# A change to a kernel

A Trainium2 kernel in Tile for eight cores. Each change is traced through the code before it is run; then its result is given, and at the end why.

## The inputs

From the reference program:

~~~python
D_MODEL = 1024
BATCH = 1
SEQ = 1024
DEPTH = 2
N_MIXERS = 2
N_LRU = (DEPTH + 1) // 2
N_FOX = DEPTH // 2
D_RNN = D_MODEL
LRU_BLOCKS = 16
LRU_BLOCK_DIM = D_RNN // LRU_BLOCKS
CONV_WIDTH = 4
LRU_C = 8.0
N_HEADS = 16
HEAD_DIM = D_MODEL // N_HEADS
Q_BLOCK = 128
D_FF = 4 * D_MODEL
EPS = 1e-6
NEG_INF = -1e30
kernel_name = "hawk_fox_interleaved_trunk"
_drawn_inputs = setup_float32
def setup_float32(seed: int = 0) -> dict:
    key = jax.random.key(0)
    ks = jax.random.split(key, 20)
    f32 = jnp.float32
    nrm = lambda k, shape, fan_in: jax.random.normal(k, shape, f32) * (fan_in ** -0.5)
    a0 = jax.random.uniform(ks[12], (N_LRU, D_RNN), f32, minval=0.9, maxval=0.999)
    return {
        "x": jax.random.normal(ks[0], (BATCH, SEQ, D_MODEL), f32),
        "mix_norm": 1.0 + 0.02 * jax.random.normal(ks[1], (DEPTH, D_MODEL), f32),
        "mlp_norm": 1.0 + 0.02 * jax.random.normal(ks[2], (DEPTH, D_MODEL), f32),
        "mlp_w1": nrm(ks[3], (DEPTH, D_MODEL, D_FF), D_MODEL),
        "mlp_w2": nrm(ks[4], (DEPTH, D_FF, D_MODEL), D_FF),
        "lru_w_in": nrm(ks[5], (N_LRU, D_MODEL, 2 * D_RNN), D_MODEL),
        "lru_conv_w": nrm(ks[6], (N_LRU, CONV_WIDTH, D_RNN), CONV_WIDTH),
        "lru_conv_b": 0.02 * jax.random.normal(ks[7], (N_LRU, D_RNN), f32),
        "lru_w_r": nrm(ks[8], (N_LRU, LRU_BLOCKS, LRU_BLOCK_DIM, LRU_BLOCK_DIM), LRU_BLOCK_DIM),
        "lru_b_r": 0.1 * jax.random.normal(ks[9], (N_LRU, LRU_BLOCKS, LRU_BLOCK_DIM), f32),
        "lru_w_i": nrm(ks[10], (N_LRU, LRU_BLOCKS, LRU_BLOCK_DIM, LRU_BLOCK_DIM), LRU_BLOCK_DIM),
        "lru_b_i": 0.1 * jax.random.normal(ks[11], (N_LRU, LRU_BLOCKS, LRU_BLOCK_DIM), f32),
        "lru_lambda": jnp.log(a0) - jnp.log1p(-a0),
        "lru_w_out": nrm(ks[13], (N_LRU, D_RNN, D_MODEL), D_RNN),
        "fox_w_in": nrm(ks[14], (N_FOX, D_MODEL, 3 * D_MODEL + N_HEADS), D_MODEL),
        "fox_b_f": jax.random.uniform(ks[15], (N_FOX, N_HEADS), f32, minval=1.0, maxval=6.0),
        "fox_q_gain": 1.0 + 0.02 * jax.random.normal(ks[16], (N_FOX, HEAD_DIM), f32),
        "fox_k_gain": 1.0 + 0.02 * jax.random.normal(ks[17], (N_FOX, HEAD_DIM), f32),
        "fox_w_out": nrm(ks[18], (N_FOX, D_MODEL, D_MODEL), D_MODEL),
    }
def setup_float32(seed=0):
    import zlib
    import numpy as np
    out = dict(_drawn_inputs(seed))
    spreads = {}
    factors = {'mix_norm': 4.195,
     'lru_b_r': 5.683,
     'lru_b_i': 3.745,
     'fox_q_gain': 8.0,
     'fox_k_gain': 8.0,
     'mlp_norm': 3.873}
    for name, (base, spread) in spreads.items():
        noise = np.random.default_rng([zlib.crc32(name.encode()), seed]).standard_normal(out[name].shape)
        drawn = base * np.exp(spread * noise) if base else spread * noise
        out[name] = __import__('jax').numpy.asarray(drawn.astype(out[name].dtype))
    for name, factor in factors.items():
        out[name] = (out[name] * factor).astype(out[name].dtype)
    return out
def setup_inputs():
    return {k: jnp.asarray(v).astype(jnp.bfloat16) for k, v in setup_float32(0).items()}
~~~

## The kernel

This version passes the check below. Lines that stand in the diff are not repeated here, as marked.

~~~python
import numpy as np
import ml_dtypes
import concourse.bass as bass
import concourse.tile as tile
from concourse import mybir
BF = mybir.dt.bfloat16
F32 = mybir.dt.float32
AF = mybir.ActivationFunctionType
OP = mybir.AluOpType
AX = mybir.AxisListType
P = 128
S = 1024
CHUNKS = ((0, 256), (256, 768), (768, 1024))
ALL8 = ("core_a", "core_b", "hbm")
GROUPS = [list(range(8))]
def input_shard_spec():
    return {
        "x": (None, None, ALL8),
        "mix_norm": (None, ALL8),
        "mlp_norm": (None, ALL8),
        "mlp_w1": (None, None, ALL8),
        "mlp_w2": (None, ALL8, None),
        "lru_conv_w": (None, None, ALL8),
        "lru_conv_b": (None, ALL8),
        "lru_w_r": (None, ALL8, None, None),
        "lru_b_r": (None, ALL8, None),
        "lru_w_i": (None, ALL8, None, None),
        "lru_b_i": (None, ALL8, None),
        "lru_lambda": (None, ALL8),
        "lru_w_out": (None, None, ALL8),
        "fox_b_f": (None, ALL8),
        "fox_w_out": (None, None, ALL8),
    }
def _consts():
    i = np.arange(P)
    ident = np.eye(P)
    blk = (i[:, None] // 64 == i[None, :] // 64).astype(np.float64)
    msk = np.where(i[None, :] > i[:, None], -1e30, 0.0)
    c = np.concatenate([ident, blk, msk], 1).astype(ml_dtypes.bfloat16)
    u = (i[:, None] <= i[None, :]).astype(np.float32)
    return c, u
def kernel(tc: tile.TileContext, ins: dict, outs: list) -> None:
    nc = tc.nc
    PE, V, A, G = nc.tensor, nc.vector, nc.scalar, nc.gpsimd
    out = outs[0][0]
    cdat, udat = _consts()
    cdram = nc.inline_tensor(cdat, name="cconst")
    udram = nc.inline_tensor(udat, name="uconst")
    x = ins["x"][0]
    with (
# ... lines 51 to 61 stand in the diff
            nc.sync.dma_start(out=xr[:, a:e, :], in_=xsrc[:, a:e, :])
        cc_t = wp.tile([P, 3 * P], BF, name="cc_t")
        nc.scalar.dma_start(out=cc_t[:], in_=cdram[:, :])
        ident, blkones, msk = cc_t[:, 0:P], cc_t[:, P:2 * P], cc_t[:, 2 * P:3 * P]
        vr0 = wp.tile([4, P], BF, name="vr0")
        G.dma_start(out=vr0[0:2, :], in_=ins["mix_norm"][:, :])
        G.dma_start(out=vr0[2:4, :], in_=ins["mlp_norm"][:, :])
        pid_s = nc.sync.partition_id()
        w_in = wp.tile([P, 8, 2, P], BF, name="w_in")
        wi = ins["lru_w_in"][0].rearrange("(k p) c -> p k c", p=P)
        nc.sync.dma_start(out=w_in[:, :, 1, :], in_=wi[:, :, bass.ds(pid_s * P + 1024, P)])
        nc.sync.dma_start(out=w_in[:, :, 0, :], in_=wi[:, :, bass.ds(pid_s * P, P)])
        vrow = wp.tile([32, P], BF, name="vrow")
        V.memset(vrow[:], 0.0)
        nc.sync.dma_start(out=vrow[0:4, :], in_=ins["lru_conv_w"][0])
        nc.sync.dma_start(out=vrow[4:5, :], in_=ins["lru_conv_b"][:, :])
        nc.sync.dma_start(out=vrow[5:6, :], in_=ins["lru_b_r"].rearrange("a b c -> a (b c)"))
        nc.sync.dma_start(out=vrow[6:7, :], in_=ins["lru_b_i"].rearrange("a b c -> a (b c)"))
        nc.sync.dma_start(out=vrow[7:8, :], in_=ins["lru_lambda"][:, :])
        for t in range(2):
            nc.sync.dma_start(out=vrow[8:9, t * 64:t * 64 + 64], in_=ins["fox_q_gain"][:, :])
            nc.sync.dma_start(out=vrow[9:10, t * 64:t * 64 + 64], in_=ins["fox_k_gain"][:, :])
        wri = wp.tile([P, 2, P], BF, name="wri")
        V.memset(wri[:], 0.0)
        for j, nm in enumerate(["lru_w_r", "lru_w_i"]):
            for t in range(2):
                G.dma_start(out=wri[t * 64:t * 64 + 64, j, t * 64:t * 64 + 64], in_=ins[nm][0, t])
        ut = wp.tile([P, P], F32, name="ut")
        bfb = wp.tile([P, 2], BF, name="bfb")
        lw_out = wp.tile([P, 8, P], BF, name="lw_out")
        w1 = [wp.tile([P, 8, 512], BF, name=f"w1_{l}") for l in range(2)]
        w2 = [wp.tile([P, 4, 1024], BF, name=f"w2_{l}") for l in range(2)]
        fq = wp.tile([P, 8, 2, P], BF, name="fq")
        fv = wp.tile([P, 8, 130], BF, name="fv")
        fw_out = wp.tile([P, 8, P], BF, name="fw_out")
        ut = wp.tile([P, P], F32, name="ut")
        bfb = wp.tile([P, 2], BF, name="bfb")
# ... lines 99 to 115 stand in the diff
            ld(ut[:], udram[:, :])
            ld(bfb[:], ins["fox_b_f"][0:1, :].to_broadcast((P, 2)))
# ... lines 118 to 132 stand in the diff
        V.memset(onec[:], 1.0)
        onesb = wp.tile([P, P], BF, name="onesb")
        V.memset(onesb[:], 1.0)
        onesf = wp.tile([P, P], F32, name="onesf")
        V.memset(onesf[:], 1.0)
        meanb = wp.tile([8, P], BF, name="meanb")
        V.memset(meanb[:], 2.0 ** -10)
        col = wp.tile([P, 16], F32, name="col")
        dcol = wp.tile([P, 8], F32, name="dcol")
        gcol = wp.tile([P, 4], F32, name="gcol")
        diag = wp.tile([P, 4, P], BF, name="diag")
        def cl(i):
            return col[:, i:i + 1]
        g_mix, g_mlp = [gcol[:, i:i + 1] for i in (0, 1)], [gcol[:, i:i + 1] for i in (2, 3)]
        convb = cl(4)
        br2, bi2, gq, gk = (dcol[:, i:i + 1] for i in range(4))
        Lh, nLh, L1 = (dcol[:, i:i + 1] for i in (5, 6, 7))
        def softplus_neg(dst, src, shape):
            n1 = ap.tile(shape, F32, tag="sp1", name="sp1")
            n2 = ap.tile(shape, F32, tag="sp2", name="sp2")
            V.tensor_scalar(out=n1[:], in0=src, scalar1=-1.0, scalar2=None, op0=OP.mult)
            V.tensor_tensor(out=n1[:], in0=n1[:], in1=src, op=OP.min)
            A.activation(out=n1[:], in_=n1[:], func=AF.Exp)
            A.activation(out=n1[:], in_=n1[:], func=AF.Ln, bias=onec[:])
            V.tensor_scalar(out=n2[:], in0=src, scalar1=0.0, scalar2=None, op0=OP.min)
            V.tensor_tensor(out=dst, in0=n1[:], in1=n2[:], op=OP.subtract)
        def params0():
            cps = mm_ps([P, 4], BF)
            PE.transpose(out=cps[:], in_=vr0[:], identity=ident[0:4, 0:4])
            V.tensor_copy(out=gcol[:], in_=cps[:])
        def params1():
            cps = mm_ps([P, 32], BF)
            PE.transpose(out=cps[:], in_=vrow[:], identity=ident[0:32, 0:32])
            V.tensor_copy(out=col[:], in_=cps[:, 0:16])
            for k in range(4):
                V.tensor_scalar(out=diag[:, k, :], in0=ident, scalar1=cl(k), scalar2=None, op0=OP.mult)
            V.tensor_scalar(out=dcol[:, 0:2], in0=col[:, 5:7], scalar1=0.5, scalar2=None, op0=OP.mult)
            V.tensor_scalar(out=dcol[:, 2:3], in0=cl(8), scalar1=125.0, scalar2=None, op0=OP.mult)
            V.tensor_scalar(out=dcol[:, 3:4], in0=cl(9), scalar1=1000.0, scalar2=None, op0=OP.mult)
            softplus_neg(dcol[:, 4:5], cl(7), [P, 1])
            V.tensor_scalar(out=dcol[:, 5:6], in0=dcol[:, 4:5], scalar1=-4.0, scalar2=None, op0=OP.mult)
            V.tensor_scalar(out=dcol[:, 6:7], in0=dcol[:, 4:5], scalar1=4.0, scalar2=None, op0=OP.mult)
            V.tensor_scalar(out=dcol[:, 7:8], in0=dcol[:, 4:5], scalar1=-8.0, scalar2=None, op0=OP.mult)
        bufY = bp.tile([P, 8, S], BF, name="bufY")
        bufX = bp.tile([P, 8, S], BF, name="bufX")
        bufG = bp.tile([P, 8, 8, P], BF, name="bufG")
        ssb = [bp.tile([8, S], BF, name=f"ssb{i}") for i in range(4)]
        res = bp.tile([P, S], F32, name="res")
        xb = bp.tile([P, 3 + S], BF, name="xb")
        hs = bp.tile([P, S], F32, name="hs")
        qA = bp.tile([P, S], BF, name="qA")
        qB = bp.tile([P, S], BF, name="qB")
        kA = bp.tile([P, S], BF, name="kA")
        kB = bp.tile([P, S], BF, name="kB")
# ... lines 187 to 207 stand in the diff
        ) as cc:
            sem_i = [0]
            def send(dst, src, acquire, **pat):
                sem = cc.sems[sem_i[0]]
                sem_i[0] += 1
                inc = cc.remote_dma_broadcast_einops(dst, src, remote_sem=sem, **pat)
                cc.wait_inc(sem, inc, acquire=[acquire])
            def allgather(buf, src, c):
                send(buf[:, :, csl(c)], src, buf[:, :, csl(c)], repeat="R p f -> S p R f")
            def send_xg(c, g):
                W = width(c)
# ... lines 219 to 228 stand in the diff
                PE.matmul(ps[:, 0:W], lhsT=onesb[:, 0:1], rhs=sq[:, 0:W], start=True, stop=True)
# ... lines 230 to 235 stand in the diff
                PE.matmul(pb[:, 0:W], lhsT=onesb[0:8, :], rhs=ssb[i][:, csl(c)], start=True, stop=True)
                r = ft()
                A.activation(out=r[:, 0:W], in_=pb[:, 0:W], func=AF.Ln, scale=1.0 / 1024, bias=epsc[:])
# ... lines 239 to 268 stand in the diff
                    PE.matmul(pb[:], lhsT=onesb[0:8, :], rhs=ssb[0][:, sl], start=True, stop=True)
                    A.activation(out=rb0[:, sl], in_=pb[:], func=AF.Ln, scale=1.0 / 1024, bias=epsc[:])
                    A.activation(out=rb0[:, sl], in_=rb0[:, sl], func=AF.Exp, scale=-0.5)
# ... lines 272 to 346 stand in the diff
                                      start=m == 0, stop=m == 3)
                    if (s0 // n) % 2:
# ... lines 349 to 355 stand in the diff
                ps = mm_ps()
                for R in range(8):
                    PE.matmul(ps[:, 0:W], lhsT=ident, rhs=bufY[:, R, csl(c)], start=R == 0, stop=R == 7)
                V.tensor_tensor(out=ps[:, 0:W], in0=ps[:, 0:W], in1=r2, op=OP.mult)
# ... lines 360 to 367 stand in the diff
                nb, b0 = W // P, a0 // P
                pcol = mm_ps([P, 4])
                for j in range(nb):
# ... lines 371 to 378 stand in the diff
                    b = b0 + j
                    ps = mm_ps([P, 130])
                    for k in range(8):
                        PE.matmul(ps[:], lhsT=bufX[:, k, b * P:(b + 1) * P], rhs=fv[:, k, :], start=k == 0, stop=k == 7)
                    V.scalar_tensor_tensor(out=fl[:, :, j], in0=ps[:, P:P + 2], scalar=rc[:, j:j + 1],
                                           in1=bfb[:], op0=OP.mult, op1=OP.add)
                    V.tensor_scalar(out=vt[:, b, :].rearrange("p (t c) -> p t c", t=2)[:, :, 0:64],
                                    in0=ps[:, 0:P].rearrange("p (t c) -> p t c", t=2),
# ... lines 387 to 398 stand in the diff
                    rr = ft()[:, 0:W]
                    A.activation(out=rr, in_=p2[:, 0:W], func=AF.Ln, bias=epsc[:])
                    A.activation(out=rr, in_=rr, func=AF.Exp, scale=-0.5)
                    for t, lo in ((tA, 0), (tB, 64)):
# ... lines 403 to 408 stand in the diff
                pcum = mm_ps([P, 2, nb])
                PE.matmul(pcum[:], lhsT=ut[:], rhs=lf[:], start=True, stop=False)
                PE.matmul(pcum[:], lhsT=onesf[:], rhs=lfp[:, :, b0:b0 + nb], start=False, stop=True)
                csp = ap.tile([P, 2, nb, 4], BF, tag="csp", name="csp")
                cr = ap.tile([P, 2, nb], F32, tag="cr", name="cr")
                V.memset(csp[:, :, :, 0], 1.0)
                V.tensor_copy(out=csp[:, :, :, 1], in_=pcum[:])
                V.tensor_tensor(out=cr[:], in0=pcum[:], in1=csp[:, :, :, 1], op=OP.subtract)
# ... lines 417 to 422 stand in the diff
                        PE.transpose(out=pa[lo:lo + 4, j * P:(j + 1) * P], in_=csp[:, t, j, :], identity=ident)
                V.tensor_copy(out=kA[64:68, csl(c)], in_=pa[64:68, 0:W])
# ... lines 425 to 430 stand in the diff
                nb, b0 = W // P, a0 // P
                npc = (e0 + 511) // 512
# ... lines 433 to 440 stand in the diff
                        for pc, c0 in enumerate(range(0, n, 512)):
                            c1 = min(c0 + 512, n)
                            s = mm_ps()
                            d1 = min(c1, n - P)
                            if d1 > c0:
                                PE.matmul(s[:, 0:d1 - c0], lhsT=ql, rhs=k[0:K, c0:d1], start=True, stop=True)
                            if c1 == n:
                                sd = s[:, d1 - c0:n - c0]
                                PE.matmul(sd, lhsT=ql, rhs=k[0:K, n - P:n], start=True, stop=False)
# ... lines 450 to 469 stand in the diff
                    dg = kb >= b0
                    d0 = off + P if dg else off
                    for hp in range(0, 2, pair):
                        st = mm_ps([P, pair, W])
                        pT = ap.tile([P, pair, W], BF, tag="pT", bufs=4, name="pT")
                        for i, (q, k, K, lo, t) in enumerate(heads[hp:hp + pair]):
                            kk = k[0:K, kb * P:(kb + 1) * P]
                            if dg:
                                PE.matmul(st[:, i, off:off + P], lhsT=kk, rhs=q[0:K, q0:q0 + P], start=True, stop=False)
                                PE.matmul(st[:, i, off:off + P], lhsT=msk, rhs=ident, start=False, stop=True)
# ... lines 480 to 517 stand in the diff
                lambda c: mix1_in(c),
                lambda c: fox_qkv(c),
                lambda c: attn(c),
                lambda c: proj(c, fw_out, g_mlp[1], 3),
# ... lines 522 to 530 stand in the diff
~~~

## The check

Each version is built for the chip and then run in the instruction-level simulator with its race detector on. The run must end, and the outputs must be finite and agree with the reference within bounds. A version can fail by a data race, a semaphore race, a deadlock, NaN or inf, wrong values, a read of memory that it has not written, or a refusal by the build. The simulator fills memory that was never written with NaN and refuses most reads of bytes that still belong to an earlier tile. Tile gives a tile its slot at its first write; tiles of one tag take their slots in the order in which the code first writes them, while other ready work may be reordered; a deadlock over slots is found when the kernel is built.

## Change 1, to the kernel above

~~~diff
--- before.py
+++ after.py
@@ -51,11 +51,11 @@
         tc.sbuf_pool(name="w", bufs=1) as wp,
         tc.sbuf_pool(name="big", bufs=1) as bp,
         tc.sbuf_pool(name="act", bufs=2) as ap,
-        tc.psum_pool(name="ps", bufs=6) as pp,
+        tc.psum_pool(name="ps", bufs=4) as pp,
         tc.psum_pool(name="ps2", bufs=1) as pp2,
     ):
-        def mm_ps(shape=None, dt=F32):
-            return pp.tile(shape or [P, 512], dt, tag="mm", name="mm")
+        def mm_ps(shape=None, dt=F32, tag="mm"):
+            return pp.tile(shape or [P, 512], dt, tag=tag, name="mm", bufs=2 if tag == "mlp" else 4)
         xr = bp.tile([P, 8, P], BF, name="xr")
         xsrc = x.rearrange("(b p) c -> p b c", p=P)
         for (a, e) in ((0, 2), (2, 8)):
@@ -99,17 +99,24 @@
         fw = ins["fox_w_in"][0].rearrange("(k p) c -> p k c", p=P)
         def ld(dst, src):
             nc.sync.dma_start(out=dst, in_=src)
+        def gate(ap_):
+            G.memset(ap_, 0.0)
         def load_lw():
+            gate(lw_out[0:1, 0, 0:1])
             ld(lw_out[:], ins["lru_w_out"][0].rearrange("(k p) c -> p k c", p=P))
         def load_w1(l):
             src = ins["mlp_w1"][l].rearrange("(k p) c -> p k c", p=P)
+            gate(w1[l][0:1, :, 0:1])
             for k in range(0, 8, 2):
                 ld(w1[l][:, k:k + 2, :], src[:, k:k + 2, :])
         def load_w2(l):
             src = ins["mlp_w2"][l].rearrange("(k p) c -> p k c", p=P)
+            gate(w2[l][0:1, :, 0:1])
             for k in range(4):
                 ld(w2[l][:, k, :], src[:, k, :])
         def load_fox():
+            gate(fv[0:1, 0, 0:1])
+            gate(fq[0:1, 0, :, 0:1])
             ld(fv[:, :, 0:P], fw[:, :, bass.ds(pid_s * P + 2048, P)])
             with nc.allow_non_contiguous_dma(reason="two forget columns"):
                 ld(fv[:, :, P:P + 2], fw[:, :, bass.ds(pid_s * 2 + 3072, 2)])
@@ -118,15 +125,17 @@
             for j in range(2):
                 ld(fq[:, :, j, :], fw[:, :, bass.ds(pid_s * P + 1024 * j, P)])
         def load_fw():
+            gate(fw_out[0:1, 0, 0:1])
             ld(fw_out[:], ins["fox_w_out"][0].rearrange("(k p) c -> p k c", p=P))
-        gates = {("lru", 0): [load_lw, lambda: load_w1(0)], ("lru", 1): [lambda: load_w2(0)],
-                 ("mlp0", 0): [load_fox], ("mlp0", 1): [load_fw, lambda: load_w1(1)],
-                 ("qkv", 0): [lambda: load_w2(1)]}
-        def gate_loads(key, inst):
+        gates = {("prep", 0): [load_lw, lambda: load_w1(0)], ("lru", 0): [lambda: load_w2(0)],
+                 ("proj1", 0): [load_fox], ("mlp0", 0): [load_fw, lambda: load_w1(1)],
+                 ("mix", 0): [lambda: load_w2(1)]}
+        def gate_loads(key):
             for f in gates.pop(key, []):
-                with tc.issue_after(inst.ins):
-                    f()
+                f()
         A.preload_act_table_set("natural_log_exp_and_others")
+        zt = wp.tile([P, 512], BF, name="zt")
+        V.memset(zt[:], 0.0)
         epsc = wp.tile([P, 1], F32, name="epsc")
         V.memset(epsc[:], 1e-6)
         onec = wp.tile([P, 1], F32, name="onec")
@@ -187,21 +196,25 @@
         vt = bp.tile([P, 8, 384], BF, name="vt")
         lfp = bp.tile([P, 2, 9], F32, name="lfp")
         def zero_init():
+            V.memset(lfp[:, :, 0:1], 0.0)
             V.memset(xb[:, 0:3], 0.0)
-            G.memset(vt[:], 1.0)
             for t in (qB, kB):
-                G.memset(t[0:64, :], 0.0)
+                V.memset(t[0:64, :], 0.0)
                 V.memset(t[0:4, :], 1.0)
             for t in (qA, kA):
+                V.memset(t[64:128, :], 0.0)
                 V.memset(t[64:68, :], 1.0)
-            V.memset(lfp[:, :, 0:1], 0.0)
+        def zero_init2():
+            G.memset(vt[:], 1.0)
+        def mmt(n, W):
+            return n * W * 0.263 / 512
         def csl(c):
             return slice(*CHUNKS[c])
         def width(c):
             return CHUNKS[c][1] - CHUNKS[c][0]
         def ft():
-            return ap.tile([P, 512], F32, tag="f", bufs=8, name="f")
-        with tc.collective(
+            return ap.tile([P, 512], F32, tag="f", bufs=9, name="f")
+        with tc.manual_schedule(), tc.collective(
             replica_groups=GROUPS,
             shared_outs=[b[:] for b in (bufY, bufX, bufG, *ssb)],
             sems=16 * len(CHUNKS),
@@ -219,10 +232,11 @@
                 xg = ap.tile([P, 512], BF, tag="xg", name="xg")
                 V.tensor_scalar(out=xg[:, 0:W], in0=res[:, csl(c)], scalar1=g, scalar2=None, op0=OP.mult)
                 allgather(bufX, xg[:, 0:W], c)
-            def send_x(i, c, g):
+            def send_x(i, c, g, pe):
                 W = width(c)
                 xn = res[:, csl(c)]
                 send_xg(c, g)
+                yield pe, 0.7 + 1.4 * W / 512
                 sq = ap.tile([P, 512], BF, tag="sq", name="sq")
                 A.activation(out=sq[:, 0:W], in_=xn, func=AF.Square)
                 ps = mm_ps([1, 512])
@@ -230,6 +244,7 @@
                 row = ap.tile([1, 512], BF, tag="row", name="row")
                 V.tensor_copy(out=row[:, 0:W], in_=ps[:, 0:W])
                 send(ssb[i][:, csl(c)], row[:, 0:W], ssb[i][:, csl(c)], repeat="R p f -> S (R p) f")
+                yield mmt(1, W), 1.6 + 2.0 * W / 512
             def rstd_bc(i, c, power):
                 W = width(c)
                 pb = mm_ps()
@@ -239,30 +254,46 @@
                 A.activation(out=r[:, 0:W], in_=r[:, 0:W], func=AF.Exp, scale=power)
                 return r[:, 0:W]
             rb0 = wp.tile([P, S], F32, name="rb0")
+            def warm(n):
+                pw = mm_ps(tag="mlp")
+                for _ in range(n):
+                    PE.matmul(pw[:], lhsT=zt[:, 0:P], rhs=zt[:], start=True, stop=True)
             def prep():
-                ssp = []
+                warm(5)
+                pt = mm_ps([P, S], BF)
+                for j in range(2):
+                    PE.transpose(out=pt[:, j * P:(j + 1) * P], in_=xr[:, j, :], identity=ident)
+                params0()
+                xg = [ap.tile([P, 512], BF, tag="xg0", bufs=3, name="xg0") for _ in CHUNKS]
+                def px(c):
+                    W = width(c)
+                    V.tensor_scalar(out=xg[c][:, 0:W], in0=pt[:, csl(c)], scalar1=g_mix[0], scalar2=None, op0=OP.mult)
+                    allgather(bufX, xg[c][:, 0:W], c)
+                px(0)
+                for j in range(2, 8):
+                    PE.transpose(out=pt[:, j * P:(j + 1) * P], in_=xr[:, j, :], identity=ident)
+                warm(2)
+                px(1)
+                sq = ap.tile([P, S], BF, tag="hid512", bufs=1, name="sq0")
+                pz = []
                 for i in range(2):
-                    ps = mm_ps([P, 512], BF)
-                    for j in range(4):
-                        PE.transpose(out=ps[:, j * P:(j + 1) * P], in_=xr[:, i * 4 + j, :], identity=ident)
                     sl = slice(i * 512, (i + 1) * 512)
-                    V.tensor_copy(out=res[:, sl], in_=ps[:])
-                    sq = ap.tile([P, 512], BF, tag="sq", name="sq")
-                    A.activation(out=sq[:], in_=res[:, sl], func=AF.Square)
-                    pz = mm_ps([1, 512])
-                    PE.matmul(pz[:], lhsT=onesb[:, 0:1], rhs=sq[:], start=True, stop=True)
-                    ssp.append(pz)
-                    if i == 0:
-                        params0()
-                        send_xg(0, g_mix[0])
+                    A.activation(out=sq[:, sl], in_=pt[:, sl], func=AF.Square)
+                    z = mm_ps([1, 512])
+                    PE.matmul(z[:], lhsT=onesb[:, 0:1], rhs=sq[:, sl], start=True, stop=True)
+                    pz.append(z)
+                    warm(2)
                 row = ap.tile([1, S], BF, tag="row0", bufs=1, name="row0")
-                for i in range(2):
-                    V.tensor_copy(out=row[:, i * 512:(i + 1) * 512], in_=ssp[i][:])
+                V.tensor_copy(out=row[:, 0:512], in_=pz[0][:])
+                A.copy(out=row[:, 512:1024], in_=pz[1][:])
                 send(ssb[0][:], row[:], ssb[0][:], repeat="R p f -> S (R p) f")
-                for c in range(1, len(CHUNKS)):
-                    send_xg(c, g_mix[0])
+                px(2)
+                V.tensor_copy(out=res[:, 0:512], in_=pt[:, 0:512])
+                A.copy(out=res[:, 512:1024], in_=pt[:, 512:1024])
+                gate_loads(("prep", 0))
                 params1()
-                zero_init()
+                warm(2)
+            def rb_all():
                 for i in range(2):
                     sl = slice(i * 512, (i + 1) * 512)
                     pb = mm_ps()
@@ -272,75 +303,83 @@
             def lru(c):
                 a0, e0 = CHUNKS[c]
                 W = e0 - a0
+                w = W / 512
                 px = mm_ps()
                 for k in range(8):
                     PE.matmul(px[:, 0:W], lhsT=w_in[:, k, 1, :], rhs=bufX[:, k, csl(c)], start=k == 0, stop=k == 7)
+                if c == 0:
+                    rb_all()
                 rb = rb0[:, csl(c)]
-                i = V.tensor_tensor(out=xb[:, 3 + a0:3 + e0], in0=px[:, 0:W], in1=rb, op=OP.mult)
-                gate_loads(("lru", c), i)
+                V.tensor_tensor(out=xb[:, 3 + a0:3 + e0], in0=px[:, 0:W], in1=rb, op=OP.mult)
+                yield mmt(8, W), 0.2 + 0.6 * (c == 0)
                 pg = mm_ps()
                 for k in range(8):
                     PE.matmul(pg[:, 0:W], lhsT=w_in[:, k, 0, :], rhs=bufX[:, k, csl(c)], start=k == 0, stop=k == 7)
                 pc = mm_ps()
                 for k in range(4):
                     PE.matmul(pc[:, 0:W], lhsT=diag[:, k, :], rhs=xb[:, a0 + k:a0 + k + W], start=k == 0, stop=k == 3)
-                xct = ap.tile([P, 512], BF, tag="xc", name="xc")
+                xct = ap.tile([P, 512], BF, tag="xc", bufs=3, name="xc")
                 xc = xct[:, 0:W]
                 V.tensor_scalar(out=xc, in0=pc[:, 0:W], scalar1=convb, scalar2=None, op0=OP.add)
-                gate = ap.tile([P, 512], BF, tag="gate", name="gate")
+                gate = ap.tile([P, 512], BF, tag="gate", bufs=3, name="gate")
                 gate = gate[:, 0:W]
-                gs = ft()[:, 0:W]
+                gs = ap.tile([P, 512], F32, tag="gs", name="gs")[:, 0:W]
                 V.tensor_tensor(out=gs, in0=pg[:, 0:W], in1=rb, op=OP.mult)
                 pr = mm_ps()
                 PE.matmul(pr[:, 0:W], lhsT=wri[:, 0, :], rhs=xc, start=True, stop=True)
                 pi = mm_ps()
                 PE.matmul(pi[:, 0:W], lhsT=wri[:, 1, :], rhs=xc, start=True, stop=True)
-                tr, ti, tt, a2, a, u = (ft()[:, 0:W] for _ in range(6))
+                yield mmt(14, W), 0.3
+                tr, ti, tt, a2 = (ft()[:, 0:W] for _ in range(4))
+                a, u = tr, ti
                 A.activation(out=gate, in_=gs, func=AF.Gelu_apprx_tanh)
                 A.activation(out=tr, in_=pr[:, 0:W], func=AF.Tanh, scale=0.5, bias=br2)
                 A.activation(out=ti, in_=pi[:, 0:W], func=AF.Tanh, scale=0.5, bias=bi2)
-                last = A.activation(out=tt, in_=tr, func=AF.Tanh, scale=nLh, bias=nLh)
-                with tc.issue_after(last.ins):
-                    pre = A.preload_act_table_set("natural_log_exp_and_others")
-                with tc.issue_after(pre.ins):
-                    A.activation(out=a2, in_=tr, func=AF.Exp, scale=L1, bias=L1)
-                    A.activation(out=a, in_=tr, func=AF.Exp, scale=Lh, bias=Lh)
-                    V.scalar_tensor_tensor(out=u, in0=ti, scalar=1.0, in1=xc, op0=OP.add, op1=OP.mult)
-                    V.scalar_tensor_tensor(out=a2, in0=a2, scalar=1.0, in1=tt, op0=OP.add, op1=OP.mult)
-                    V.tensor_scalar(out=a2, in0=a2, scalar1=1e-19, scalar2=None, op0=OP.max)
-                    A.activation(out=a2, in_=a2, func=AF.Ln)
-                    A.activation(out=a2, in_=a2, func=AF.Exp, scale=0.5)
+                A.activation(out=tt, in_=tr, func=AF.Tanh, scale=nLh, bias=nLh)
+                V.scalar_tensor_tensor(out=u, in0=ti, scalar=1.0, in1=xc, op0=OP.add, op1=OP.mult)
+                yield 0, 1.6 + 2 * w
+                A.preload_act_table_set("natural_log_exp_and_others")
+                A.activation(out=a2, in_=tr, func=AF.Exp, scale=L1, bias=L1)
+                V.scalar_tensor_tensor(out=a2, in0=a2, scalar=1.0, in1=tt, op0=OP.add, op1=OP.mult)
+                V.tensor_scalar(out=a2, in0=a2, scalar1=1e-19, scalar2=None, op0=OP.max)
+                A.activation(out=a, in_=tr, func=AF.Exp, scale=Lh, bias=Lh)
+                A.activation(out=a2, in_=a2, func=AF.Ln)
+                A.activation(out=a2, in_=a2, func=AF.Exp, scale=0.5)
+                yield 0, 1.6 + 2.5 * w
                 V.scalar_tensor_tensor(out=u, in0=u, scalar=0.5, in1=a2, op0=OP.mult, op1=OP.mult)
                 V.tensor_tensor_scan(out=hs[:, csl(c)], data0=a, data1=u,
                                      initial=0.0 if c == 0 else hs[:, a0 - 1:a0], op0=OP.mult, op1=OP.add)
-                y = ap.tile([P, 512], BF, tag="y", name="y")
+                y = ap.tile([P, 512], BF, tag="y", bufs=2, name="y")
                 V.tensor_tensor(out=y[:, 0:W], in0=gate, in1=hs[:, csl(c)], op=OP.mult)
                 allgather(bufY, y[:, 0:W], c)
+                gate_loads(("lru", c))
+                yield 0, 2.6 + 5.0 * w
             def proj(c, w, g, ssi):
                 W = width(c)
                 ps = mm_ps()
                 for k in range(8):
                     PE.matmul(ps[:, 0:W], lhsT=w[:, k, :], rhs=bufY[:, k, csl(c)], start=k == 0, stop=k == 7)
                 V.tensor_tensor(out=res[:, csl(c)], in0=ps[:, 0:W], in1=res[:, csl(c)], op=OP.add)
-                send_x(ssi, c, g)
+                yield from send_x(ssi, c, g, mmt(8, W))
+                gate_loads((f"proj{ssi}", c))
             def mlp(l, c):
                 W = width(c)
                 n = 512 // W
-                hid = ap.tile([P, 4, 512], BF, tag="hid", name="hid")
+                hid = ap.tile([P, 4, W], BF, tag=f"hid{W}", bufs=1, name="hid")
                 for m0 in range(0, 4, n):
-                    ps = mm_ps([P, n, W])
+                    ps = mm_ps([P, n, W], tag="mlp")
                     for m in range(n):
                         for k in range(8):
                             PE.matmul(ps[:, m, :], lhsT=w1[l][:, k, (m0 + m) * P:(m0 + m + 1) * P],
                                       rhs=bufX[:, k, csl(c)], start=k == 0, stop=k == 7)
                     r = ap.tile([P, n, W], BF, tag="relu", name="relu")
-                    i = A.activation(out=r[:], in_=ps[:], func=AF.Square)
-                    gate_loads((f"mlp{l}", c), i)
+                    A.activation(out=r[:], in_=ps[:], func=AF.Square)
                     V.scalar_tensor_tensor(out=hid[:, m0:m0 + n, 0:W], in0=ps[:], scalar=0.0, in1=r[:],
                                            op0=OP.is_gt, op1=OP.mult)
-                rs = ap.tile([P, 8, 512], BF, tag="rs", name="rs")
+                    yield mmt(8, 512), 1.0 * (m0 + n == 4)
+                rs = ap.tile([P, 8, W], BF, tag=f"rs{W}", bufs=1, name="rs")
                 for s0 in range(0, 8, n):
-                    ps = mm_ps([P, n, W])
+                    ps = mm_ps([P, n, W], tag="mlp")
                     for s in range(n):
                         for m in range(4):
                             PE.matmul(ps[:, s, :], lhsT=w2[l][:, m, (s0 + s) * P:(s0 + s + 1) * P], rhs=hid[:, m, 0:W],
@@ -349,7 +388,11 @@
                         A.copy(out=rs[:, s0:s0 + n, 0:W], in_=ps[:])
                     else:
                         V.tensor_copy(out=rs[:, s0:s0 + n, 0:W], in_=ps[:])
+                    if s0 + n < 8:
+                        yield mmt(4, 512), 0
                 send(bufY[:, :, csl(c)], rs[:, :, 0:W], bufY[:, :, csl(c)], rearrange="R p S f -> S p R f")
+                gate_loads((f"mlp{l}", c))
+                yield mmt(4, 512), 2.6 + 4.0 * W / 512
             def mlp_sum(l, c, out_ap, ssi):
                 W = width(c)
                 r2 = rstd_bc(ssi, c, -1.0)
@@ -360,8 +403,9 @@
                 V.tensor_tensor(out=out_ap, in0=ps[:, 0:W], in1=res[:, csl(c)], op=OP.add)
             def mix1_in(c):
                 mlp_sum(0, c, res[:, csl(c)], 1)
-                send_x(2, c, g_mix[1])
-            heads = ((qA, kA, 68, 64, 0), (qB, kB, P, 0, 1))
+                yield from send_x(2, c, g_mix[1], mmt(9, width(c)))
+                gate_loads(("mix", c))
+            heads = ((qA, kA, P, 64, 0), (qB, kB, P, 0, 1))
             def fox_qkv(c):
                 a0, e0 = CHUNKS[c]
                 W = e0 - a0
@@ -371,8 +415,7 @@
                     PE.matmul(pcol[:, j:j + 1], lhsT=ssb[2][:, (b0 + j) * P:(b0 + j + 1) * P],
                               rhs=onesb[0:8, 0:1], start=True, stop=True)
                 rc = ap.tile([P, 4], F32, tag="rc", name="rc")
-                i = A.activation(out=rc[:, 0:nb], in_=pcol[:, 0:nb], func=AF.Ln, scale=1.0 / 1024, bias=epsc[:])
-                gate_loads(("qkv", c), i)
+                A.activation(out=rc[:, 0:nb], in_=pcol[:, 0:nb], func=AF.Ln, scale=1.0 / 1024, bias=epsc[:])
                 A.activation(out=rc[:, 0:nb], in_=rc[:, 0:nb], func=AF.Exp, scale=-0.5)
                 fl = ap.tile([P, 2, nb], F32, tag="fl", name="fl")
                 for j in range(nb):
@@ -387,12 +430,14 @@
                                     scalar1=rc[:, j:j + 1], scalar2=None, op0=OP.mult)
                 lf = ap.tile([P, 2, nb], F32, tag="lf", name="lf")
                 softplus_neg(lf[:], fl[:], [P, 2, nb])
+                yield nb * 0.6, 0
                 for j, (tA, tB, gc) in enumerate(((qA, qB, gq), (kA, kB, gk))):
                     ps = mm_ps()
                     for k in range(8):
                         PE.matmul(ps[:, 0:W], lhsT=fq[:, k, j, :], rhs=bufX[:, k, csl(c)], start=k == 0, stop=k == 7)
                     sq = ap.tile([P, 512], BF, tag="sq", name="sq")
                     A.activation(out=sq[:, 0:W], in_=ps[:, 0:W], func=AF.Square, scale=125.0)
+                    yield mmt(8, W), 0.4 + W / 1024
                     p2 = mm_ps()
                     PE.matmul(p2[:, 0:W], lhsT=blkones, rhs=sq[:, 0:W], start=True, stop=False)
                     PE.matmul(p2[:, 0:W], lhsT=meanb[:], rhs=ssb[2][:, csl(c)], start=False, stop=True)
@@ -403,6 +448,7 @@
                         V.scalar_tensor_tensor(out=t[lo:lo + 64, csl(c)], in0=ps[lo:lo + 64, 0:W],
                                                scalar=gc[lo:lo + 64, :], in1=rr[lo:lo + 64, :],
                                                op0=OP.mult, op1=OP.mult)
+                    yield mmt(2, W), 0
                 for j in range(nb):
                     b = b0 + j
                     V.tensor_tensor(out=lfp[:, :, b + 1:b + 2], in0=lfp[:, :, b:b + 1], in1=lf[:, :, j:j + 1], op=OP.add)
@@ -417,6 +463,7 @@
                 V.tensor_copy(out=csp[:, :, :, 2], in_=cr[:])
                 V.tensor_tensor(out=cr[:], in0=cr[:], in1=csp[:, :, :, 2], op=OP.subtract)
                 V.tensor_copy(out=csp[:, :, :, 3], in_=cr[:])
+                yield 0.1, 1.2
                 pa = mm_ps([P, 512], BF)
                 for t, lo in ((0, 64), (1, 0)):
                     for j in range(nb):
@@ -425,6 +472,7 @@
                 V.tensor_copy(out=kB[0:4, csl(c)], in_=pa[0:4, 0:W])
                 V.memset(qA[64:65, csl(c)], 0.0)
                 V.memset(qB[0:1, csl(c)], 0.0)
+                yield nb * 0.3, 1.0
             def attn(c):
                 a0, e0 = CHUNKS[c]
                 W = e0 - a0
@@ -433,8 +481,8 @@
                 nm = ap.tile([P, 2, nb, npc], F32, tag="nm", name="nm")
                 if npc > 1:
                     V.memset(nm[:], 3e38)
-                for (q, k, K, lo, t) in heads:
-                    for j in range(nb):
+                for j in range(nb):
+                    for (q, k, K, lo, t) in heads:
                         b = b0 + j
                         n = (b + 1) * P
                         ql = q[0:K, b * P:(b + 1) * P]
@@ -450,20 +498,37 @@
                                 PE.matmul(sd, lhsT=ident, rhs=msk, start=False, stop=True)
                             V.tensor_reduce(out=nm[:, t, j, pc:pc + 1], in_=s[:, 0:c1 - c0], axis=AX.X, op=OP.max,
                                             negate=True)
+                        yield 0.07 * (b + 2), 0.08 * b
                 negm = ap.tile([P, 2, nb], BF, tag="negm", name="negm")
                 if npc > 1:
                     V.tensor_reduce(out=negm[:], in_=nm[:], axis=AX.X, op=OP.min)
                 else:
                     V.tensor_copy(out=negm[:], in_=nm[:, :, :, 0])
+                yield 0, 0.8
                 pa = mm_ps([P, 512], BF)
                 for (q, k, K, lo, t) in heads:
                     for j in range(nb):
                         PE.transpose(out=pa[lo:lo + 1, j * P:(j + 1) * P], in_=negm[:, t, j:j + 1], identity=ident)
                 V.tensor_copy(out=qA[64:65, csl(c)], in_=pa[64:65, 0:W])
                 A.copy(out=qB[0:1, csl(c)], in_=pa[0:1, 0:W])
+                yield 0.2 * nb, 0.4 + W / 1000
                 po = [pp2.tile([P, 512], F32, tag=f"O{t}", name=f"O{t}") for t in range(2)]
                 nk = e0 // P
                 pair = 2 if W <= 256 else 1
+                LOOK = 2
+                def pv(kb, hp, pT):
+                    off = max(kb * P, a0) - a0
+                    dg = kb >= b0
+                    d0 = off + P if dg else off
+                    for i, (q, k, K, lo, t) in enumerate(heads[hp:hp + pair]):
+                        vl = vt[:, kb, t * P:(t + 1) * P]
+                        if dg:
+                            PE.matmul(po[t][:, off:off + P], lhsT=vl, rhs=pT[:, i, off:off + P], start=kb == 0,
+                                      stop=True, skip_group_check=True)
+                        if d0 < W:
+                            PE.matmul(po[t][:, d0:W], lhsT=vl, rhs=pT[:, i, d0:W], start=kb == 0, stop=False,
+                                      skip_group_check=True)
+                pend = []
                 for kb in range(nk):
                     q0 = max(kb * P, a0)
                     off = q0 - a0
@@ -480,38 +545,41 @@
                             if d0 < W:
                                 PE.matmul(st[:, i, d0:W], lhsT=kk, rhs=q[0:K, a0 + d0:e0], start=True, stop=True)
                         A.activation(out=pT[:, :, off:W], in_=st[:, :, off:W], func=AF.Exp)
-                        for i, (q, k, K, lo, t) in enumerate(heads[hp:hp + pair]):
-                            vl = vt[:, kb, t * P:(t + 1) * P]
-                            if dg:
-                                PE.matmul(po[t][:, off:off + P], lhsT=vl, rhs=pT[:, i, off:off + P], start=kb == 0,
-                                          stop=True, skip_group_check=True)
-                            if d0 < W:
-                                PE.matmul(po[t][:, d0:W], lhsT=vl, rhs=pT[:, i, d0:W], start=kb == 0, stop=False,
-                                          skip_group_check=True)
+                        pend.append((kb, hp, pT))
+                        if len(pend) > LOOK:
+                            pv(*pend.pop(0))
+                        yield mmt(2, 2 * (W - off) if pair == 2 else W - off), 0.1
+                while pend:
+                    pv(*pend.pop(0))
+                    yield mmt(1, W), 0.2
                 rl = ft()
                 A.activation(out=rl[0:64, 0:W], in_=po[0][64:128, 0:W], func=AF.Ln)
                 A.activation(out=rl[64:128, 0:W], in_=po[1][0:64, 0:W], func=AF.Ln)
                 A.activation(out=rl[:, 0:W], in_=rl[:, 0:W], func=AF.Exp, scale=-1.0)
-                o = ap.tile([P, 512], BF, tag="o", name="o")
+                o = ap.tile([P, 512], BF, tag="o", bufs=1, name="o")
                 V.tensor_tensor(out=o[0:64, 0:W], in0=po[0][0:64, 0:W], in1=rl[0:64, 0:W], op=OP.mult)
                 V.tensor_tensor(out=o[64:128, 0:W], in0=po[1][64:128, 0:W], in1=rl[64:128, 0:W], op=OP.mult)
                 allgather(bufY, o[:, 0:W], c)
+                yield 0, 2.6 + 6.0 * W / 512
             def finish(c):
                 a0, e0 = CHUNKS[c]
                 W = e0 - a0
                 nb, b0 = W // P, a0 // P
-                xf = ap.tile([P, 512], BF, tag="xf", name="xf")
+                xf = ap.tile([P, 512], BF, tag="xf", bufs=1, name="xf")
                 mlp_sum(1, c, xf[:, 0:W], 3)
+                yield mmt(9, W), 0.8 + 1.2 * W / 512
                 ps = mm_ps([P, nb, P], BF)
                 for j in range(nb):
                     PE.transpose(out=ps[:, j, :], in_=xf[:, j * P:(j + 1) * P], identity=ident)
-                xo = ap.tile([P, nb, P], BF, tag="xo", name="xo")
+                xo = ap.tile([P, nb, P], BF, tag="xo", bufs=1, name="xo")
                 V.tensor_copy(out=xo[:], in_=ps[:])
                 gs = bufG[:, b0:b0 + nb, :, :]
                 send(gs, xo[:], gs, repeat="R p j c -> S p j R c")
                 nc.sync.dma_start(out=out.rearrange("(b p) c -> p b c", p=P)[:, b0:b0 + nb, :],
                                   in_=gs.rearrange("p j r c -> p j (r c)"))
-            stages = [
+                yield 0.3, 0
+            names = ["lru", "projL", "mlp0", "mix", "qkv", "attn", "projF", "mlp1", "fin"]
+            runs = [
                 lambda c: lru(c),
                 lambda c: proj(c, lw_out, g_mlp[0], 1),
                 lambda c: mlp(0, c),
@@ -522,9 +590,42 @@
                 lambda c: mlp(1, c),
                 lambda c: finish(c),
             ]
-            rank = [2, 0, 4, 0, 2, 3, 0, 4, 0]
-            nch = len(CHUNKS)
+            nst, nch = len(runs), len(CHUNKS)
+            zero_init()
             prep()
-            order = sorted((s + c, rank[s], c, s) for c in range(nch) for s in range(len(stages)))
-            for _, _, c, s in order:
-                stages[s](c)
+            zero_init2()
+            state = [dict(s=0, g=runs[0](c), u=0, ready=0.0) for c in range(nch)]
+            def allowed(c):
+                if c == 0 or state[c]["s"] >= nst:
+                    return state[c]["s"] < nst
+                me, pr = state[c], state[c - 1]
+                if names[me["s"]] == "lru":
+                    return pr["s"] > 0 or pr["u"] > me["u"] + (me["u"] >= 2)
+                if names[me["s"]] == "attn" and me["u"] >= 2 * width(c) // P + 2:
+                    return pr["s"] > me["s"]
+                if names[me["s"]] in ("qkv", "attn"):
+                    return pr["s"] > names.index("qkv")
+                return True
+            t = 0.0
+            while any(st["s"] < nst for st in state):
+                cand = [c for c in range(nch) if allowed(c)]
+                ready = [c for c in cand if state[c]["ready"] <= t]
+                if not ready:
+                    t1 = min(state[c]["ready"] for c in cand)
+                    if t1 - t > 1.2:
+                        warm(int((t1 - t - 0.6) / 0.43))
+                    t = t1
+                    continue
+                c = min(ready, key=lambda c: (names[state[c]["s"]][:3] == "mlp", state[c]["s"], c))
+                st = state[c]
+                try:
+                    pe, lat = next(st["g"])
+                except StopIteration:
+                    st["s"] += 1
+                    st["u"] = 0
+                    if st["s"] < nst:
+                        st["g"] = runs[st["s"]](c)
+                    continue
+                st["u"] += 1
+                t += pe
+                st["ready"] = t + lat
~~~

### Trace

1. Hunks in order.
 - PSUM: pool `ps` bufs 6→4; `mm_ps` gains tag "mlp" with 2 slots, "mm" has 4; `ps2` unchanged.
 - Loads: `gate` memsets by GpSimd before each weight load; the `gates` keys move; `zt` is added.
 - `zero_init` is split; qA and kA rows 64..127 are zeroed.
 - `tc.manual_schedule()` is entered; stages become generators; "f" goes from 8 to 9 slots.
 - `prep` keeps one tile `pt` for all transposes; `xg0`, `warm` and `rb_all` are added.
 - lru: new tag "gs", xc/gate at 3 slots, `a, u = tr, ti`. mlp: `hid{W}`, `rs{W}` with 1 slot each.
 - heads: K of head A 68→128. attn: loop swap, delayed `pv`; o, xf, xo at 1 slot.
 - A build-time dispatcher interleaves the chunks.

2. PSUM count: mm 4 + mlp 2 + O0 + O1 = 8 banks. `pt` is [128,1024] bf16 = 2048 bytes, one bank. The largest mlp tile is n·W·4 = 2048 bytes. Eight banks are exactly filled.

3. SBUF in bytes per partition, small tiles rounded up to 32.
 - "w": cc_t 768, vr0 256, w_in 4096, vrow 256, wri 512, ut 512, bfb 32, lw_out 2048, w1 16384, w2 16384, fq 4096, fv 2080, fw_out 2048, zt 1024, small ones 64, onesb 256, onesf 512, meanb 256, col/dcol/gcol 128, diag 1024, rb0 4096: 56832.
 - "big": xr 2048, three buffers 49152, ssb 8192, res 4096, xb 2080, hs 4096, q/k 8192, vt 6144, lfp 96: 84096.
 - "act": f 18432, xg 2048, sq 2048, row 2048, xg0 3072, hid 6144, row0 2048, xc 3072, gate 3072, gs 4096, y 2048, rs 12288, relu 2048, pT 4096, o/xf/xo 3072, the rest about 700: about 70340.
 - Total about 211270 against the about 208 KiB that the Trainium skill's SBUF page leaves after the descriptor scratch. It fits, by some 1.6 KB; this margin is thin.

4. Does K=128 for head A read unwritten rows? `V.memset(t[64:128, :], 0.0)` covers 64..127 of both qA and kA, then 64:68 becomes 1.0. Rows 0:64 come from fox_qkv. Rows 68..127 add 0·0. Head B already used 128 rows. Closed by that memset.

5. Are all weights loaded, in code order, before their first reader? lw_out and w1[0] come at the end of prep; w2[0] before lru(0)'s last yield; fq, fv, ut, bfb at the end of projL chunk 0; fw_out and w1[1] in mlp0 chunk 0; w2[1] in mix chunk 0. Chunk 1 cannot finish lru before chunk 0 has `s > 0`, and qkv of chunk 1 needs chunk 0 past qkv. Each load therefore precedes its reader. `gate` inside lru is a local name; `load_*` reads the outer one. The memset and the DMA overlap in bytes, so Tile orders them.

6. prep: "mm" holds pt, the params0 tile, then z0 and z1: four slots at most, and the params0 tile is read early. `pt` is read by V and A and written by PE in one bank; the PSUM page says such pairs collide, and Tile's same-bank tracking serialises them within a tensor. `warm` writes only zt products into "mlp", which no generator keeps over a yield.

7. Do yields hold too many "mm" slots? lru keeps pr and pi over its second yield. Running the dispatcher: c0 first unit ends t=1.05; c1 first 3.16; c0 second 5.00 (pr0, pi0 held); c1 second 8.68 (four held). Then c0 is ready since 5.30 and has the lowest index, so its third unit reads pr0 and pi0 before c2's px is issued. c2's second unit (t=9.93 to 11.77) finds pr1, pi1 held, and its own pr2, pi2 make four. Next come c0's fourth unit, which takes no PSUM, and c1's third, which frees two; c2's third follows after c1's fourth. The peak is exactly four with no extra request at the peak.

8. Tags "gs" (2), "xc" (3), "gate" (3), "f" (9) in the same run: gs0 and gs1 are live, gs0 is read by c0's third unit before gs2 is written. Gate peaks at three. "f": c0 has tr, ti, a2 when c1 takes its four; seven. These close.

9. In-place reuse `a, u = tr, ti`: tt and a2 read tr before `A.activation(out=a, in_=tr...)` overwrites it, and u reads ti elementwise in place. The scan for chunk 1 comes at u=4, which needs chunk 0 out of lru, so `hs[:, a0-1:a0]` is written.

10. c0 enters mlp0 at about t=24.9 and issues its last w2 unit, ending at about 36.7. c2 leaves its proj at about 41.4, so it enters mlp0 afterwards. The rs slot then waits only for c0's send, already issued. A later overlap would need c0 in mlp1 while c2 is inside mlp0; the key puts c2's lower stage first whenever it is ready, leaving only its 1.0 window, and c0 must first cross mix, qkv, attn and projF. c2's mlp1 must wait for c1's attn. No meeting was found, though the whole dispatch was not run by hand.

11. attn: units per chunk before `po` are 2·nb + 1 + 1, and `allowed` stops at `2 * width(c) // P + 2` until the previous chunk has left attn, so O0/O1 with one slot are not asked for early. pT: pend reaches 3 before the pop; 4 slots. `pv` starts at kb=0 and runs in kb order, so accumulation matches the old code.

12. Remote reuse of bufX and bufY: a later send into a chunk still follows data gathered from every core that depends on that core's earlier reads (y needs pg; xg needs proj's ps; o needs q, k, v). Sends number 37, each taking its own semaphore, under 48. Every core runs the same fixed dispatch.

13. Weighing: no certain fault appears. The riskiest places are the slot peak of step 7, closed by the `min` key choosing c0's third unit first, and the 1.6 KB of SBUF left in step 3. The hid256 sharing is the remaining doubt. The forecast is a pass, with a slot deadlock as the likeliest failure.

Verdict before the run: it passes the check (chance of passing: 76 in 100).

### Result

The version passed the check.

## Why change 1 passed

A near version deadlocked:

~~~text
concourse.bass_interp.DeadlockException: Deadlock detected!
Tile f_381 (needed by I-429, InstActivation from kernel.py::342) is waiting for a slot of tag 'f' (without tag= or offset=, a tile's tag is its name) of pool 'act' (bufs=9); all of that tag's slots are held by f_359, f_360, f_362, f_378, f_379, f_380, f_417, f_418, f_419.
If the tiles on a line above must be live at the same time, raise bufs= for their tag or give some of them another tag.
Core 0, ins I-430, InstTensorScalarPtr from kernel.py::343 deadlocked waiting for instruction I-429, InstActivation from kernel.py::342 to complete in instruction I-430
[cut]
~~~

From that version to this one:

~~~diff
--- before.py
+++ after.py
@@ -601,5 +601,7 @@
                 me, pr = state[c], state[c - 1]
                 if names[me["s"]] == "lru":
-                    return pr["s"] > 0 or pr["u"] > me["u"]
+                    return pr["s"] > 0 or pr["u"] > me["u"] + (me["u"] >= 2)
+                if names[me["s"]] == "attn" and me["u"] >= 2 * width(c) // P + 2:
+                    return pr["s"] > me["s"]
                 if names[me["s"]] in ("qkv", "attn"):
                     return pr["s"] > names.index("qkv")
~~~

The place that failed is tag "f" in the three interleaved `lru` generators. Each writes tr, ti and tt in its third unit and a2 in its fourth; a, u (the slots of tr and ti) and a2 stay live into the fifth unit, whose multiply reads a2 last and whose scan then reads a and u.

In the near version a chunk needed only `pr["u"] > me["u"]`. Chunk 2's third unit could then precede chunk 1's fourth, and chunk 1's fourth could precede chunk 0's fifth. With the printed delays they do: chunk 2's third unit falls at about t=12.1, chunk 1's fourth at 13.3 and chunk 0's fifth at 14.6. The message fits: f_359, f_360 and f_362 are chunk 0's tr, ti and a2; f_378 to f_380 chunk 1's tr, ti, tt; f_417 to f_419 chunk 2's. Nine slots are held. I-429 wants f_381, chunk 1's a2: counted from the hunk header, line 342 is the Exp that first writes a2. I-430, on line 343, is the multiply of a2 by tt and waits for it. Chunk 0's freeing fifth unit is issued behind I-430 on the same engine.

`(me["u"] >= 2)` asks for a lead of two. Chunk 1's fourth unit needs chunk 0's u above 4, so its fifth has been issued; chunk 2's third needs chunk 1's fourth. Three chunks never hold "f" together, and by issue order two hold at most six. The rule comes from the code and the message: where, under a manual schedule, the next tile finds all of the tag's slots held and the unit that would free one is issued behind that tile's write, or behind an instruction that waits for it, on the same engine, the build deadlocks; issue order can put the freeing unit first, or `bufs=` can be raised or some tiles given another tag. The added attn line likewise guards O0/O1; its removal alone is not run.

On a chip. No chip run of this version is shown, and a pass in the simulator leaves that open.

The trace in hindsight. The forecast was right. Step 7 decided it: its dispatch has chunk 2's third unit after chunk 1's fourth, and chunk 0's fifth before that follows from the same rule. The line behind this, `(me["u"] >= 2)`, was never quoted.

Step 8 is false twice. "when c1 takes its four; seven": chunk 1 then takes three, beside chunk 0's a, u and a2, so six by issue order; its a2 is issued only after chunk 0's fifth unit. "Gate peaks at three": two, since chunk 2's gate also follows chunk 0's fifth.

The pass settles the SBUF margin of step 3 and the hid256/rs256 doubt of step 10, not run by hand to the end.

To carry over. When a manual schedule interleaves generators that keep pool tiles over a yield, count the slots each holds per unit and check that the dispatch rule issues the unit that frees them before another generator asks for one too many.
